# A change to a kernel

A Trainium2 kernel in raw Bass. Each change is traced through the code before it is run; then its result is given, and at the end why.

## The inputs

From the reference program:

~~~python
D_MODEL = 1024
BATCH = 1
SEQ = 256
DEPTH = 2
DEC_BATCH = 8
DEC_SEQ = 8
PAST_LEN = 1024
PAGE_SIZE = 128
N_META = 16
N_HEADS = 16
N_KV_HEADS = 2
HEAD_DIM = D_MODEL // N_HEADS
GROUP = N_HEADS // N_KV_HEADS
ATT_W = N_HEADS * HEAD_DIM
KV_W = N_KV_HEADS * HEAD_DIM
WINDOW = 128
BLOCK = 128
ATT_SCALE = HEAD_DIM ** -0.5
REC_W = 5 * D_MODEL // 4
REC_BLOCKS = 16
REC_BW = REC_W // REC_BLOCKS
CONV_W = 4
LRU_C = 8.0
D_FF = 3 * D_MODEL
N_EXPERTS = 8
TOP_K = 2
EXPERT_FF = 3 * D_MODEL // 2
N_DENSE = (DEPTH + 1) // 2
N_MOE = DEPTH // 2
IN_SIZES = (ATT_W, KV_W, KV_W, REC_W, REC_W, D_MODEL, D_MODEL)
IN_W = sum(IN_SIZES)
RMS_EPS = 1e-6
kernel_name = 'hybrid_swa_sink_rglru_moe_step'
~~~

The reference program's inputs, by name, type and shape:

~~~text
x_prompt: float32 [1, 256, 1024]
x_sample: float32 [8, 8, 1024]
cache_k: float32 [2, 8, 128, 2, 64]
cache_v: float32 [2, 8, 128, 2, 64]
state_conv: float32 [2, 8, 3, 1280]
state_rglru: float32 [2, 8, 1280]
meta_tokens: float32 [16, 1024]
ln_mix: float32 [2, 1024]
w_in: float32 [2, 1024, 5888]
attn_sinks: float32 [2, 16]
w_conv: float32 [2, 4, 1280]
b_conv: float32 [2, 1280]
w_rg_a: float32 [2, 16, 80, 80]
b_rg_a: float32 [2, 1280]
w_rg_i: float32 [2, 16, 80, 80]
b_rg_i: float32 [2, 1280]
rg_lambda: float32 [2, 1280]
w_att_proj: float32 [2, 1024, 1024]
w_rec_proj: float32 [2, 1280, 1024]
w_out: float32 [2, 1024, 1024]
ln_ffn: float32 [2, 1024]
w_ffn_gate: float32 [1, 1024, 3072]
w_ffn_up: float32 [1, 1024, 3072]
w_ffn_down: float32 [1, 3072, 1024]
w_router: float32 [1, 1024, 8]
b_router: float32 [1, 8]
w_exp_gate: float32 [1, 8, 1024, 1536]
w_exp_up: float32 [1, 8, 1024, 1536]
w_exp_down: float32 [1, 8, 1536, 1024]
ln_final: float32 [1024]
~~~

## The kernel

This version passes the check below. Parts that the changes do not touch are left out, as marked.

~~~python
from contextlib import ExitStack
import numpy as np
import concourse.bass as bass
from concourse import mybir
F32 = mybir.dt.float32
F32R = mybir.dt.float32r
I32 = mybir.dt.int32
U32 = mybir.dt.uint32
ALU = mybir.AluOpType
ACT = mybir.ActivationFunctionType
AX = mybir.AxisListType.X
P = 128
D = 1024
KD = D // P
META, SEQ, SB, SS = 16, 256, 8, 8
TP = META + SEQ
TS = SB * SS
T = TP + TS
WIN = 128
HD = 64
# ... lines 21 to 23 left out
EP = CW - 1 + SS
EXT = CW - 1 + TP + SB * EP
# ... lines 26 to 34 left out
N_IN = 46
# ... lines 36 to 67 left out
OUT = slice(META, T)
# ... lines 69 to 75 left out
ATT_UNITS = [("A", 0), ("B", 0), ("B", 1), ("B", 2), ("A", 1), ("A", 2), ("B", 3), ("B", 4), ("B", 5), ("B", 6), ("B", 7), ("A", 3),
# ... lines 77 to 79 left out
N_PT = 7
# ... lines 81 to 84 left out
ATT_W = {"A": 128, "B": 256, "C": 144, "D": 136}
ATT_N = {"A": 4, "B": 2, "C": 2, "D": 2}
# ... lines 87 to 95 left out
def beside(u):
    return max(w for w in units(series(u)) if side(w) == side(u))
def leads(u):
# ... lines 99 to 104 stand in the diff
    return 6 + side(u), 128 * (place(u) % 3) if series(u) == N_SERIES - 1 else 256 * (place(u) % 2)
CONST_SIZES = [("ident", 128), ("ones", 128), ("mA", 256), ("mB", 256), ("mC", 144), ("mD", 136),
               ("tri", 128), ("iota", 128), ("rank", 24), ("valid", 24)]
# ... lines 108 to 110 left out
    out, at = {}, 0
# ... lines 112 to 122 left out
def build_step(nc, w_mix, w_ffn, w_moe, x_in, consts_in, par_in, misc_in, state_in, kc_in, vc_in,
               o_y, o_kp, o_vp, o_ks, o_vs, o_state):
    with ExitStack() as ctx:
# ... lines 126 to 128 left out
        def at(name, shape, dt, off):
            n = int(np.prod(shape[1:])) * 4
            assert off + n <= 212800, (name, off + n)
            used[name] = (off, off + n)
            return nc.alloc_sbuf_tensor_at(name, shape, dt, offset=base + off)
# ... lines 134 to 142 left out
        qkx = at("qkx", [P, 20, T], F32, 65024)
# ... lines 144 to 149 left out
        xc = at("xc", [P, KR, T], F32, XC_)
        ig = at("ig", [P, KR, T], F32, I_)
        xch = at("xch", [P, KR, T], F32R, 78464)
# ... lines 153 to 158 stand in the diff
        hs = at("hs", [P, KR, T], F32, E_)
        rect = at("rect", [P, KR, T], F32, I_)
        rech = at("rech", [P, KR, T], F32R, R_)
# ... lines 162 to 204 left out
        kc = at("kc", [P, SB, WIN + SS], F32, o); o += 4352
        vc = at("vc", [P, SB, P], F32, o); o += 4096
        vp = at("vp", [P, 3, P], F32, o); o += 1536
# ... lines 208 to 212 left out
        qt = at("qt", [P, (TP - 256 + TS) * 8], F32, o)
# ... lines 214 to 241 left out
        ps = [ctx.enter_context(nc.psum_tensor(f"ps{i}", [P, 512], F32)) for i in range(8)]
        def sem(name):
            return ctx.enter_context(nc.semaphore(name))
# ... lines 245 to 254 left out
        x_added, z_evac = sem("x_added"), sem("z_evac")
        ext_history, ext_ready, conv_saved, xc_split = sem("ext_history"), sem("ext_ready"), sem("conv_saved"), sem("xc_split")
        gate_evac = sem("gate_evac")
# ... lines 258 to 263 stand in the diff
        xc_used, att_hi, att_lo = sem("xc_used"), sem("att_hi"), sem("att_lo")
        ap_post, rp_post, mg_split = sem("ap_post"), sem("rp_post"), sem("mg_split")
        lru_pair, m2_done, m_sqrt = sem("lru_pair"), sem("m2_done"), sem("m_sqrt")
# ... lines 267 to 292 left out
        out_done, kv_out_done, state_out_done = sem("out_done"), sem("kv_out_done"), sem("state_out_done")
# ... lines 294 to 296 left out
        ident, ones = const("ident"), const("ones")
# ... lines 298 to 304 left out
        def samples(t):
            return t[:, :, TP:T].rearrange("p k (b s) -> p k b s", b=SB)
        def kept(l):
            return slice(META if l else 0, T)
        def gain(n):
            return lnf if n == 4 else p_(n // 2, "ln_ffn" if n % 2 else "ln_mix")
        def att_part(u):
            kind, i = ATT_UNITS[u]
            bank, a = out_at(u)
            o = ps[bank][:, a:a + 256]
            if kind == "A":
                return qkx[:, 2 * i:2 * i + 2, 0:P], o[:, 0:256].rearrange("p (k n) -> p k n", k=2)
            if kind == "B":
                return qkx[:, i, P:2 * P], o[:, 0:P]
            if kind == "C":
                return qkx[:, 0:KD, 2 * P:TP], o[:, 0:P].rearrange("p (h s) -> p h s", h=KD)
            first = TP + 2 * SS * i
            return (qkx[:, 0:KD, first:first + 2 * SS].rearrange("p h (b s) -> p h b s", b=2),
# ... lines 323 to 327 left out
        def _(sy):
# ... lines 329 to 337 left out
            def stream(src, c0, first, n):
                with sy.Fori(0, (n - first) // 4) as i:
                    for j in range(4):
                        c = c0 + first + j
                        sy.wait_ge(pe_chunk, i * 4 + (c + 1 - RING))
                        sy.dma_start(raw[slot(c)][:, :], src[i * 4 + (first + j)]).then_inc(raw_loaded[slot(c)], 16)
            def mix(l, first, n):
                c0 = BASE[l]
                stream(w_mix[l], c0, first, C_SIDE)
# ... lines 347 to 380 left out
        def _(pool):
# ... lines 382 to 389 left out
            for l in range(2):
                z0 = N_IN * l
# ... lines 392 to 394 left out
                else:
                    pool.wait_ge(kv_out_done, 16 * 5)
                    pool.wait_ge(pv_mm, NU)
                pool.dma_start(kc[:, :, 0:WIN], kc_in[l]).then_inc(kcache_loaded, 16)
# ... lines 399 to 410 left out
                if l == 0:
                    pool.wait_ge(zero_set, 1)
                    zeros = zero[:, :].unsqueeze(1).to_broadcast([P, D // P, P])
                    pool.dma_start(tok_d[DUMP:DUMP + SLOTS, :].rearrange("p (a f) -> p a f", f=P), zeros).then_inc(tok_written, 16)
                    pool.memset(vp[:, 2, :], 0.0).then_inc(v_zero, 1)
# ... lines 416 to 422 stand in the diff
                if l == 1:
                    pool.wait_ge(state_out_done, 16)
                pool.wait_ge(ext_ready, 2 * (l + 1))
                pool.tensor_copy(stout[:, 0:30].rearrange("p (k j) -> p k j", k=KR), ext[:, :, TP:TP + 3])\
                    .then_inc(conv_saved, 1)
                pool.tensor_copy(stout[:, 30:270].rearrange("p (k b j) -> p k b j", k=KR, b=SB), seqs(ext)[:, :, :, SS:EP])\
                    .then_inc(conv_saved, 1)
                pool.wait_ge(k_ready, l + 1)
                pool.wait_ge(z_evac, z0 + 2)
                pool.dma_start(o_kp[l], qkx[:, 8, TP - WIN:TP]).then_inc(kv_out_done, 16)
                pool.dma_start(o_vp[l], qkx[:, 9, TP - WIN:TP]).then_inc(kv_out_done, 16)
                pool.dma_start(o_ks[l], kc[:, :, SS:WIN + SS]).then_inc(kv_out_done, 16)
# ... lines 435 to 441 stand in the diff
                pool.tensor_copy(stout[:, 280:360].rearrange("p (k b) -> p k b", k=KR),
                                 samples(hs)[:, :, :, SS - 1]).then_inc(h_saved, 1)
# ... lines 444 to 453 left out
            for half, copied in ((0, tok_a), (1, tok_b)):
                for t in range(NT):
                    pool.wait_ge(copied, t + 1)
                    pool.dma_start(tok_d[TR * t:TR * t + TR, 512 * half:512 * half + 512], xt[0:TR, t, 512 * half:512 * half + 512])\
# ... lines 458 to 469 left out
            with pool.Fori(0, n_rounds) as r:
# ... lines 471 to 492 left out
                            pool.dma_start(ysum[0:TR, t, :], ysum_d[TR * t:TR * t + TR, :]).then_inc(ysum_loaded, 16)
                pool.wait_ge(ysum_loaded, r * (16 * NT) + 16 * NT)
# ... lines 495 to 501 stand in the diff
            def copy(out, in_):
                return nc.scalar.activation(out, in_, ACT.Copy)
            def hi(c, i=0, step=0):
# ... lines 505 to 508 left out
                copy(whi[slot(c)][:, :, :], raw[slot(c)][:, :].rearrange("p (k n) -> p k n", n=P)).then_inc(hi_done, 1)
# ... lines 510 to 527 left out
            def second_hi(h):
                act.wait_ge(raw_loaded[1] if h else second_half, 16)
                copy(whi[1][:, 4 * h:4 * h + 4, :], raw[1][:, 512 * h:512 * h + 512].rearrange("p (k n) -> p k n", n=P))\
# ... lines 531 to 548 left out
            for l in range(2):
                c0, u0 = BASE[l], NU * l
                root(2 * l)
                def project(m0, n, tile0):
                    with act.Fori(0, n // 4) as i:
                        for j in range(4):
                            c = c0 + m0 + j
                            hi(c + 2, i, 4)
                            act.wait_ge(pe_chunk, i * 4 + (c + 1))
                            copy(qkx[:, bass.ds(i * 4 + (tile0 + j), 1), kept(l)], ps[c % 2][:, kept(l)]).then_inc(z_evac, 1)
                def exps(u):
# ... lines 560 to 567 stand in the diff
                    act.wait_ge(pt_mm, u0 + u + 1)
                    if u >= N_PT:
                        act.wait_ge(pv_mm, u0 + u - N_PT + 1)
                    src = ps[turn_bank(u)][:, :].rearrange("p (i n) -> p i n", i=4)
                    kind, _ = ATT_UNITS[u]
# ... lines 573 to 581 stand in the diff
                    copy(dst, src).then_inc(o_evac, 1)
                for j in range(N_U):
                    if l:
# ... lines 585 to 589 left out
                    if 1 <= j <= KD:
                        act.wait_ge(nt_done, KD * l + j)
                        copy(xnh[:, j - 1, :], nt[:, j - 1, :]).then_inc(xhi_done, 1)
                    if l == 0 and j == KD + 1:
                        act.wait_ge(c_ready, 1)
                        nc.scalar.activation(sp_e[:, :], sp_e[:, :], ACT.Exp, scale=-1.0).then_inc(sp_exp, 1)
                act.wait_ge(z_evac, N_IN * l + N_U)
                project(N_U, 4, 0)
# ... lines 598 to 608 stand in the diff
                    copy(dst, ps[(c0 + j) % 2][:, kept(l)]).then_inc(z_evac, 1)
                for b in range(N_SERIES + 1):
                    j = C_H + 4 * b
# ... lines 612 to 634 left out
                act.wait_ge(z_evac, N_IN * l + N_Q + N_MG)
                def merge_gates(j):
                    nc.scalar.activation(gates[:, 2 * j:2 * j + 2, kept(l)], gates[:, 2 * j:2 * j + 2, kept(l)], ACT.Sigmoid).then_inc(gates_ready, 1)
                for pair in range(N_G // 2):
                    half, gate = pair // 2, pair % 2
# ... lines 640 to 646 stand in the diff
                        if gate == 0 and i in (0, 4, 1):
                            act.wait_ge(edges_mm, 7 * duo + {0: 1, 4: 2, 1: 3}[i])
                        elif gate == 0 and i == 2:
# ... lines 650 to 659 left out
                def factors(t):
                    k = KR * l + t
                    nc.scalar.activation(asq[:, t, :], rg[:, t, :], ACT.Exp, scale=c2[:, k:k + 1])
                    nc.scalar.activation(mul[:, t, :], rg[:, t, :], ACT.Tanh, scale=cm[:, k:k + 1])
                    ins = nc.scalar.activation(rg[:, t, :], rg[:, t, :], ACT.Exp, scale=c1[:, k:k + 1])
                    if t % 2:
                        ins.then_inc(lru_pair, 1)
                def gelu(a, b):
                    act.wait_ge(z_evac, N_IN * l + N_Q + N_MG + b)
                    nc.scalar.activation(yr[:, a:b, kept(l)], yr[:, a:b, kept(l)], ACT.Gelu_apprx_tanh).then_inc(yr_ready, 1)
                def gelu_out(t):
                    act.wait_ge(pe_chunk, c0 + C_Y + t + 1)
                    nc.scalar.activation(yr[:, t, kept(l)], ps[t % 4][:, kept(l)], ACT.Gelu_apprx_tanh).then_inc(z_evac, 1)
# ... lines 673 to 675 left out
                def att_high(half):
                    part = slice(4 * half, 4 * half + 4)
                    copy(atth[:, part, kept(l)], qkx[:, part, kept(l)]).then_inc(att_hi, 1)
# ... lines 679 to 698 left out
                def rec_high(t):
                    act.wait_ge(rec_ready, KR * l + t + 1)
                    copy(rech[:, t, kept(l)], rect[:, t, kept(l)]).then_inc(rec_hi, 1)
# ... lines 702 to 738 left out
            def mhi(q, r=0):
# ... lines 740 to 742 left out
                copy(mwhi[q % MSPLIT][:, :, :], mraw[q % MRING][:, :].rearrange("p (k n) -> p k n", n=512)).then_inc(mhi_done, 1)
# ... lines 744 to 759 left out
            for t in range(NT):
                copy(xt[0:TR, t, 0:512], ps[TOK_BANK[t]][0:TR, :]).then_inc(tok_a, 1)
            act.wait_ge(tok_mm, KD)
            for t in range(NT):
                copy(xt[0:TR, t, 512:D], ps[TOK_BANK[NT + t]][0:TR, :]).then_inc(tok_b, 1)
            act.wait_ge(top_gap, 1)
            nc.scalar.activation(e2[0:TR, :], dlt[0:TR, :], ACT.Exp).then_inc(top_exp, 1)
# ... lines 767 to 769 left out
            def high_rows(e, f, r):
                act.wait_ge(xt_mm, r * (2 * NE) + (2 * e + f + 1))
                copy(xeh[e % 2][:, 4 * f:4 * f + 4, :], ps[5 + f][:, :].rearrange("p (k n) -> p k n", k=4)).then_inc(xe_hi, 1)
            def expert(e, r):
# ... lines 774 to 780 left out
                for j in range(N_EXP):
# ... lines 782 to 796 left out
                    if j in (12, 24, 30):
                        n = 3 * e + (12, 24, 30).index(j)
                        act.wait_ge(t_mm, r * (3 * NE) + (n + 1))
                        copy(hth[n % 2][:, :, :], ps[4][:, :].rearrange("p (k n) -> p k n", k=4)).then_inc(ht_hi, 1)
                    if not last and j in (24, 25):
                        high_rows(e + 1, j - 24, r)
                    if last and j == 12:
                        act.wait_ge(st_mm, r + 1)
                        copy(selt[:, :], ps[7][:, 0:T]).then_inc(st_evac, 1)
# ... lines 806 to 827 left out
        def _(ve):
# ... lines 829 to 856 left out
            def normal(n, k):
                tokens, root = (OUT, ps[1][:, 0:T - META]) if n == 4 else (slice(0, T), rstd[:, :])
# ... lines 859 to 863 left out
            def softplus(part):
# ... lines 865 to 867 left out
                if part == 0:
# ... lines 869 to 873 left out
                    top, bottom, d = slice(0, 64), slice(64, P), SINK0["D"]
# ... lines 875 to 937 left out
            for l in range(2):
                c0, u0 = BASE[l], NU * l
                for j in range(N_U):
# ... lines 941 to 948 left out
                    v.tensor_tensor(qkx[:, 8 + j, :], ps[j % N_BANKS][:, 0:T], rstd[:, :], ALU.mult).then_inc(z_evac, 1)
# ... lines 950 to 955 left out
                def lines():
                    ve.wait_ge(z_evac, N_IN * l + 12)
                    v.tensor_copy(ext[:, :, 3:3 + TP], qkx[:, 10:20, 0:TP]).then_inc(ext_ready, 1)
                    v.tensor_copy(seqs(ext)[:, :, :, 3:EP],
                                  qkx[:, 10:20, TP:T].rearrange("p k (b s) -> p k b s", b=SB)).then_inc(ext_ready, 1)
                    ve.wait_ge(ext_ready, 2 * (l + 1))
                    ve.wait_ge(ext_history, 2 * (l + 1))
                def conv(t):
                    w = p_(l, "w_conv")
                    lines_in = ((lambda j: ext[:, t, j:j + TP], xc[:, t, 0:TP]), (lambda j: seqs(ext)[:, t, :, j:j + SS], samples(xc)[:, t, :, :]))
# ... lines 966 to 982 left out
                def maxima(u):
                    kind, k = ATT_UNITS[u]
                    n, w, q = ATT_N[kind], ATT_W[kind], place(u)
                    mask = const("m" + kind)
                    s0 = SINK0[kind] + (n * k if kind in "AB" else 0)
# ... lines 988 to 990 left out
                        ve.wait_ge(pt_mm, u0 + u - SERIES + 1)
                    each = n // 2
# ... lines 993 to 999 stand in the diff
                    v.tensor_tensor(dsk[q][:, 0:n], neg[q][:, 0:n], ns, ALU.subtract).then_inc(s_neg, 1)
                def weights(u):
                    kind, _ = ATT_UNITS[u]
                    n, w, q = ATT_N[kind], ATT_W[kind], place(u)
# ... lines 1004 to 1010 stand in the diff
                lines()
                for j in range(13, C_H):
# ... lines 1013 to 1017 left out
                for b in range(N_SERIES + 1):
# ... lines 1019 to 1021 left out
                    if b == 2:
                        ve.wait_ge(z_evac, N_IN * l + N_Q)
                        v.tensor_copy(qt[:, 0:128].rearrange("p (h s) -> p h s", h=KD), qkx[:, 0:8, 256:TP])
                        v.tensor_copy(qt[:, 128:].rearrange("p (b h s) -> p h b s", b=SB, h=KD),
                                      qkx[:, 0:8, TP:T].rearrange("p h (b s) -> p h b s", b=SB)).then_inc(qt_ready, 1)
# ... lines 1027 to 1048 left out
                def states():
                    ve.wait_ge(state_loaded, 16 * (l + 1))
                    first = samples(rg)[:, :, :, 0]
                    step(v.tensor_tensor(h_in[:, :, :], stin[:, 240:320].rearrange("p (k b) -> p k b", k=KR), first, ALU.mult))
                    step(v.memset(first, 0.0))
                def inputs(a, b):
# ... lines 1055 to 1057 left out
                    first = samples(ig)[:, a:b, :, 0]
                    step(v.tensor_tensor(first, first, h_in[:, a:b, :], ALU.add))
                def squares(n):
                    ve.wait_ge(lru_pair, 5 * l + n + 1)
                    pair = slice(2 * n, 2 * n + 2)
# ... lines 1063 to 1069 left out
                for t in range(OWN_GELU):
# ... lines 1071 to 1075 left out
                    v.tensor_copy(yr[:, t, kept(l)], ps[t % 4][:, kept(l)]).then_inc(z_evac, 1)
                    if 1 <= t <= 5:
                        squares(t - 1)
                def rect_(t):
# ... lines 1080 to 1082 left out
                    else:
                        ve.wait_ge(z_evac, N_IN * l + N_Q + N_MG + t + 1)
                    v.tensor_tensor(rect[:, t, kept(l)], hs[:, t, kept(l)], yr[:, t, kept(l)], ALU.mult).then_inc(rec_ready, 1)
                lo(c0 + C_Y + 9)
                for half in range(2):
                    part = slice(4 * half, 4 * half + 4)
                    ve.wait_ge(att_hi, 2 * l + half + 1)
                    v.tensor_tensor(attl[:, part, kept(l)], qkx[:, part, kept(l)], f32(atth[:, part, kept(l)]), ALU.subtract).then_inc(att_lo, 4)
# ... lines 1091 to 1208 left out
            rows = slice(0, TR)
# ... lines 1210 to 1344 left out
        def _(pe):
            mm = nc.tensor.matmul
            def three(out, wh, wl, xh, xl, start, stop):
                mm(out, wh, xh, start=start, stop=False)
                mm(out, wh, xl, start=False, stop=False)
                return mm(out, wl, xh, start=False, stop=stop)
            def sum_squares(n):
                pe.wait_ge(acc_done, (KD - 1) * (n + 1))
                mm(ps[7][:, 0:T], ones, acc[:, :], start=True, stop=True).then_inc(sumsq_done, 1)
# ... lines 1354 to 1368 left out
            def first_chunk():
                for k in range(8):
# ... lines 1371 to 1373 left out
                    ins = mm(ps[0][:, 0:T], raw[0][:, P * k:P * k + P], x[:, k, :], start=k == 0, stop=k == 7)
                ins.then_inc(pe_chunk, 1)
            pe.wait_ge(zero_set, 1)
            for n in range(N_WARM[0]):
                mm(ps[7][:, 0:P], zero[:, :], zero[:, :], start=True, stop=True)
            for l in range(2):
                c0, u0 = BASE[l], NU * l
                for j in range(N_U):
                    if j >= N_BANKS:
                        pe.wait_ge(z_evac, N_IN * l + j - N_BANKS + 1)
# ... lines 1384 to 1390 left out
                pe.wait_ge(xlo_done, KD * (l + 1))
                for j in range(N_U, C_H):
                    pe.wait_ge(z_evac, N_IN * l + j - 1)
# ... lines 1394 to 1408 stand in the diff
                    if u == 0 and l:
                        pe.wait_ge(v_zero, 3)
                    n = SERIES * series(u)
                    if n and leads(u):
                        pe.wait_ge(s_neg, u0 + n)
                        pe.wait_ge(pt_copied, 2 * (u0 + n - 2 + 2 * side(u)))
                    if kind == "A":
                        pe.wait_ge(z_evac, N_IN * l + 12 + 2 * k + 2)
                    elif kind == "B":
                        pe.wait_ge(z_evac, N_IN * l + 12 + k + 1)
                    elif kind == "C":
                        pe.wait_ge(qt_ready, l + 1)
                    elif kind == "D":
                        pe.wait_ge(k_ready, l + 1)
                    for i in range(2):
                        for g in range(2):
                            r = slice(64 * g, 64 * g + 64)
                            bank, a = score_at(u, g)
                            bank = ps[bank][:, a:min(a + 256, 512)]
                            if kind == "A":
                                ins = mm(bank[:, 128 * i:128 * i + 128], qkx[r, 2 * k + i, 0:128], qkx[r, 8, 0:128], start=True, stop=True)
                            elif kind == "D":
                                b = 2 * k + i
                                ins = mm(bank[64 * i:64 * i + 64, 0:ATT_W["D"]], qt[r, 128 + 64 * b:192 + 64 * b], kc[r, b, :], start=True, stop=True)
                            elif i == 0 and kind == "B":
                                ins = mm(bank[:, 0:256], qkx[r, k, 128:256], qkx[r, 8, 0:256], start=True, stop=True)
                            elif i == 0:
                                ins = mm(bank[:, 0:144], qt[r, 0:128], qkx[r, 8, 128:TP], start=True, stop=True)
                    ins.then_inc(s_mm, 1)
                def turn(u):
                    kind, _ = ATT_UNITS[u]
                    q, w = place(u), ATT_W[kind]
                    pe.wait_ge(p_norm, u0 + u + 1)
                    pe.wait_ge(s_neg, u0 + units(series(u))[-1] + 1)
# ... lines 1443 to 1456 stand in the diff
                    q = u % N_PT
                    pe.wait_ge(pt_copied, 2 * (u0 + u + 1))
                    bank, a = out_at(u)
                    n = SERIES * series(u)
                    if u == 0:
                        pe.wait_ge(v_ready, 4 * (l + 1))
                    if n and leads(u):
                        pe.wait_ge(o_evac, u0 + n - 2 + 2 * side(u))
                    if series(u) == N_SERIES - 2 and bank == 7:
                        pe.wait_ge(pt_copied, 2 * (u0 + SERIES * (N_SERIES - 1) + 1))
                    o = ps[bank][:, a:a + 256]
                    for i in range(2):
                        for g in range(2):
                            r = slice(64 * g, 64 * g + 64)
                            if kind == "A":
                                ins = mm(o[r, 128 * i:128 * i + 128], vp[:, 0, r], pt[q][:, 2 * g + i, :], start=True, stop=True)
# ... lines 1473 to 1479 stand in the diff
                            for g in range(2):
                                r = slice(64 * g, 64 * g + 64)
# ... lines 1482 to 1488 stand in the diff
                        turn(u)
                    if b == 1:
# ... lines 1491 to 1497 left out
                    for j in range(C_H + 4 * b, min(C_H + 4 * b + 4, N_Q + N_MG)):
                        pe.wait_ge(z_evac, N_IN * l + j - 1)
                        chunk(c0 + j, ps[j % 2][:, kept(l)], xnh[:, :, kept(l)], xnl[:, :, kept(l)])
                def gate_in(pair, c, i, k, half, start=False, stop=False):
                    tile = GATE_SLOT[i, k]
                    return three(gate_bank(pair, i)[:, 0:T], whi[slot(c)][:, tile, :], wlo[slot(c)][:, tile, :], xch[:, 5 * half + k, :],
                                 xcl[:, 5 * half + k, :], start, stop)
                def gate_edges(pair, low, high, half):
                    for n in range(3):
                        for rows, (c, i, k, start, stop) in ((slice(0, 64), low), (slice(64, P), high)):
                            tile, t = GATE_SLOT[i, k], 5 * half + k
                            w, xin = (wlo if n == 2 else whi)[slot(c)], xcl if n == 1 else xch
                            ins = mm(gate_bank(pair, i)[:, 0:T], w[rows, tile, :], xin[rows, t, :], start=start and n == 0, stop=stop and n == 2)
                    return ins
                def bank_free(pair, i):
# ... lines 1513 to 1517 left out
                    elif pair:
                        pe.wait_ge(z_evac, N_IN * l + N_Q + N_MG)
                    elif i == 4:
                        pe.wait_ge(o_evac, NU * (l + 1) - 2)
                for half in range(2):
                    one, two = 2 * half, 2 * half + 1
                    c, d = c0 + C_G + 2 * one, c0 + C_G + 2 * two
                    done = 7 * (2 * l + half)
                    for i in range(5):
                        if i in (0, 3):
                            pe.wait_ge(lo_done, c + 1 + i // 3)
                        pe.wait_ge(xc_split, KR * l + 5 * half + i + 1)
                        bank_free(one, i)
                        gate_in(one, c + i // 3, i, i, half, start=True)
                    gate_edges(one, (c, 0, 1, False, True), (c, 1, 0, False, False), half).then_inc(edges_mm, 1)
                    gate_edges(one, (c + 1, 3, 4, False, False), (c + 1, 4, 3, False, True), half).then_inc(edges_mm, 1)
                    pe.wait_ge(edges_mm, done + 1)
                    gate_edges(one, (c, 1, 2, False, True), (c, 2, 1, False, False), half).then_inc(edges_mm, 1)
# ... lines 1536 to 1539 left out
                    gate_edges(two, (d, 1, 2, True, False), (d, 2, 1, True, False), half).then_inc(edges_mm, 1)
                    pe.wait_ge(edges_mm, done + 3)
                    gate_edges(one, (c, 2, 3, False, True), (c + 1, 3, 2, False, True), half).then_inc(pe_chunk, 2)
# ... lines 1543 to 1545 left out
                    gate_edges(two, (d + 1, 3, 4, True, False), (d + 1, 4, 3, True, False), half).then_inc(edges_mm, 1)
                    pe.wait_ge(edges_mm, done + 4)
                    gate_edges(two, (d, 0, 1, True, False), (d, 1, 0, False, False), half).then_inc(edges_mm, 1)
                    pe.wait_ge(edges_mm, done + 5)
                    gate_edges(two, (d, 2, 3, False, False), (d + 1, 3, 2, False, False), half).then_inc(edges_mm, 1)
                    for i in range(5):
                        if i in (0, 2):
                            pe.wait_ge(edges_mm, done + (7 if i else 6))
                        ins = gate_in(two, d + i // 3, i, i, half, stop=True)
                        ins.then_inc(*((pe_chunk, 1) if i in (2, 4) else (whole_mm, 1)))
                for m in range(KR):
                    if m < 3:
                        pe.wait_ge(gate_evac, 20 * l + (13, 16, 20)[m])
                    pe.wait_ge(z_evac, N_IN * l + N_Q + N_MG + (m - 1 if m < 2 else max(m - 3, 0)))
                    chunk(c0 + C_Y + m, ps[m % 4][:, kept(l)], xnh[:, :, kept(l)], xnl[:, :, kept(l)])
                for m in range(N_A):
                    if m in (0, 3, 4, 5):
                        pe.wait_ge(z_evac, N_IN * (l + 1) + {0: -3, 3: -2, 4: -1, 5: 0}[m])
# ... lines 1564 to 1578 left out
                def by_tokens(features, weights, stop=False):
                    for t in range(NT):
                        ins = mm(ps[7][0:TR, 9 * t:9 * t + 9], features[:, TR * t:TR * t + TR], weights, start=False, stop=stop and t == NT - 1)
                    return ins
                def products(k):
                    if k == 0:
                        mm(ps[7][0:TR, 0:9 * NT], zero[:, 0:TR], zero[:, 0:9 * NT], start=True, stop=False)
                    pe.wait_ge(x_added, 16 + k + 1)
                    by_tokens(x[:, k, :], wr9[:, k, :])
                def feature_rows(k):
                    pe.wait_ge(xg_done, k + 1)
                    for t in range(NT):
                        ins = nc.tensor.transpose(ps[TOK_BANK[NT * (k // 4) + t]][0:TR, P * (k % 4):P * (k % 4) + P],
                                                  xg[k][:, TR * t:TR * t + TR], ident)
# ... lines 1593 to 1596 left out
                for m in range(N_O):
                    if m >= 2:
                        pe.wait_ge(x_added, 16 * l + m - 1)
                    if l == 1 and m == 0:
                        pe.wait_ge(router_set, 2)
                        mm(ps[6][:, 0:1], const("tri"), ones[:, 0:1], start=True, stop=True).then_inc(iota_mm, 1)
# ... lines 1603 to 1638 left out
            def keep_clock(count):
                for n in range(count):
                    mm(ps[1][:, :], onesr[:, :], mwhi[0][:, n % 2, :], start=True, stop=True)
# ... lines 1642 to 1647 left out
            mm(ps[4][0:TR, 0:24], trir[0:TR, 0:TR], msk[0:TR, 0:24], start=True, stop=False)
            mm(ps[4][0:TR, 8:24], onesr[0:TR, 0:TR], msk[0:TR, 0:16], start=False, stop=False)
            mm(ps[4][0:TR, 16:24], onesr[0:TR, 0:TR], msk[0:TR, 0:8], start=False, stop=True).then_inc(pos_mm, 1)
            for s in range(NT):
                ins = mm(ps[7][0:TR, 128:136], onesr[0:TR, 0:TR], msk[0:TR, NE * s:NE * s + NE], start=s == 0, stop=s == NT - 1)
            ins.then_inc(pos_mm, 1)
            def slot_rows(e, bank=7):
                for t in range(NT):
                    ins = mm(ps[bank][:, 0:NR], sel[0:TR, t, :], rr[0:TR, NR * (NE * t + e):NR * (NE * t + e) + NR],
# ... lines 1657 to 1659 left out
            def chosen_rows(r):
                for f in range(2):
                    pe.wait_ge((tok_a, tok_b)[f], NT)
                    for t in range(NT):
                        pe.wait_ge(sel_built, r * (NT * NE) + t + 1)
                        for k in range(4):
                            at_ = 512 * f + P * k
                            ins = mm(ps[5 + f][:, P * k:P * k + P], xt[0:TR, t, at_:at_ + P], sel[0:TR, t, :].bitcast(F32),
                                     start=t == 0 and k == 0, stop=t == NT - 1 and k == 3)
                    ins.then_inc(xt_mm, 1)
            def turn_rows(e, f, r):
                pe.wait_ge(xe_loaded[e % 2], r * (16 * (NE // 2 - 1 + e % 2)) + 16 * ((e + 1) // 2))
                for k in range(4 * f, 4 * f + 4):
                    ins = nc.tensor.transpose(ps[5 + f][:, P * (k % 4):P * (k % 4) + P], xe[e % 2][:, P * k:P * k + P], ident)
                ins.then_inc(xt_mm, 1)
            def expert(e, r):
                c0 = e * N_EXP
                def passes(j, lhs_h, lhs_l, out, n, start, stop, low_rows=None):
                    hi, lo = mwhi[(c0 + j) % MSPLIT], mwlo[(c0 + j) % MRING]
                    mm(out, lhs_h, hi[:, n, :], start=start, stop=False)
                    mm(out, lhs_h, lo[:, n, :], start=False, stop=False)
                    if low_rows is not None:
                        pe.wait_ge(xe_lo, low_rows)
                    return mm(out, lhs_l, hi[:, n, :], start=False, stop=stop)
                def into(j0, bank):
                    h, l = xeh[e % 2], xel[e % 2]
                    for d in range(4):
                        first = j0 == 0 and d % 2 == 0
                        rows = r * (2 * NE) + (2 * e + d // 2 + 1)
                        if first:
                            pe.wait_ge(xe_hi, rows)
                        pe.wait_ge(mlo_done, r * N_MOE + (c0 + j0 + d + 1))
                        for n in range(2):
                            k = 2 * d + n
                            ins = passes(j0 + d, h[:, k, :], l[:, k, :], ps[bank][:, :], n, k == 0, k == KD - 1,
                                         rows if first and n == 0 else None)
# ... lines 1696 to 1704 left out
                def turn_hidden(n):
# ... lines 1706 to 1708 left out
                    for k in range(4):
                        ins = nc.tensor.transpose(ps[4][:, P * k:P * k + P], eh[:, P * k:P * k + P], ident)
# ... lines 1711 to 1732 left out
                def sums(m):
# ... lines 1734 to 1738 left out
                    for t in range(NT):
                        ins = nc.tensor.transpose(ps[5 + m % 3][:, TR * t:TR * t + TR], ysum[0:TR, t, P * m:P * m + P], ident[0:TR, 0:TR])
# ... lines 1741 to 1755 left out
                if last:
                    pe.wait_ge(idx_ready, r * NE + NE)
                    for t in range(NT):
                        ins = nc.tensor.transpose(ps[7][:, TR * t:TR * t + TR], sel[0:TR, t, :].bitcast(F32), ident[0:TR, 0:TR])
# ... lines 1760 to 1784 left out
                if last:
# ... lines 1786 to 1790 left out
                    for m in range(4):
                        out = ps[SC_BANK[m]][:, OUT]
                        mm(out, yeh[:, P * m:P * m + P], selt[:, OUT], start=True, stop=False)
                        mm(out, yel[:, P * m:P * m + P], selt[:, OUT], start=False, stop=True).then_inc(sc_mm, 1)
                    pe.wait_ge(ye_hi, r * 2 + 2)
                    for m in range(4, KD):
                        mm(ps[SC_BANK[m]][:, OUT], ys[:, P * m:P * m + P], selt[:, OUT].bitcast(F32), start=True, stop=True)\
# ... lines 1798 to 1805 left out
            for k in range(KD):
                pe.wait_ge(sq_done, KD * 4 + k + 1)
                for h in range(4):
                    ins = mm(ps[0][32 * h:32 * h + 32, 0:QUARTER], ones[:, 0:32], sq[:, k, META + QUARTER * h:META + QUARTER * h + QUARTER],
# ... lines 1810 to 1812 left out
            for h in range(4):
                ins = mm(ps[1][:, QUARTER * h:QUARTER * h + QUARTER], ident[:, 32 * h:32 * h + 1].to_broadcast([P, P]), rstd[:, 0:QUARTER], start=True, stop=True)
            ins.then_inc(rstd_spread, 1)
def kernel(**inputs):
# ... lines 1817 to 1829 left out
    def gate_chunks(wa, wi):
# ... lines 1831 to 1837 left out
        for j in range(N_G):
            half, gate, part = j // 4, j // 2 % 2, j % 2
# ... lines 1840 to 1867 left out
    def mask(s, w):
# ... lines 1869 to 1894 left out
    ins = {"w_mix": w_mix, "w_ffn": w_ffn, "w_moe": w_moe, "x_in": x_in, "consts_in": consts, "par_in": par,
           "misc_in": misc, "state_in": state, "kc_in": kc, "vc_in": vc}
# ... lines 1897 to 1915 left out
~~~

## The check

Each version is built for the chip and then run in the instruction-level simulator with its race detector on. The run must end, and the outputs must be finite and agree with the reference within bounds. A version can fail by a data race, a semaphore race, a deadlock, NaN or inf, wrong values, a read of memory that it has not written, or a refusal by the build. The simulator fills memory that was never written with NaN and refuses most reads of bytes that still belong to an earlier tile.

## Change 1, to the kernel above

~~~diff
--- before.py
+++ after.py
@@ -99,6 +99,9 @@
     return all(side(w) != side(u) for w in units(series(u)) if w < u)
 def score_at(u, g):
     return 2 + 2 * side(u) + g, (0, 136, 272, 0, 256)[place(u)] if series(u) == N_SERIES - 1 else 256 * (place(u) % 2)
+def unit_rows(tile, kind):
+    n, w = ATT_N[kind], ATT_W[kind]
+    return tile[:, 0:n * w].rearrange("p (i w) -> p i w" if kind in "AB" else "p (w i) -> p i w", i=n)
 def turn_bank(u):
     return (7, 2, 3, 4, 5)[place(u)] if series(u) == N_SERIES - 1 else 2 + place(u)
 def out_at(u):
@@ -153,6 +156,7 @@
         xcl = at("xcl", [P, KR, T], F32R, E_)
         vnew = at("vnew", [P, SB, P], F32, I_)
         sp = [at(f"sp{i}", [P, 512], F32, I_ + 4096 + 2048 * i) for i in range(SERIES + 1)]
+        vends = at("vends", [P, TP - 256 + TS, 2], F32, 92096)
         pt = [at(f"pt{i}", [P, 4, P], F32, R_ + 2048 * i) for i in range(N_PT)]
         asq = at("asq", [P, KR, T], F32, E_)
         mul = at("mul", [P, KR, T], F32, 78464)
@@ -258,6 +262,7 @@
         kcache_loaded, vcache_loaded, state_loaded = sem("kcache_loaded"), sem("vcache_loaded"), sem("state_loaded")
         qt_ready = sem("qt_ready")
         k_ready, vt_mm, v_ready, v_zero = sem("k_ready"), sem("vt_mm"), sem("v_ready"), sem("v_zero")
+        vends_zero, vends_ready = sem("vends_zero"), sem("vends_ready")
         yr_ready, gates_ready = sem("yr_ready"), sem("gates_ready")
         s_mm, s_neg, p_exp, p_norm = sem("s_mm"), sem("s_neg"), sem("p_exp"), sem("p_norm")
         pt_mm, pt_copied, pv_mm, o_evac = sem("pt_mm"), sem("pt_copied"), sem("pv_mm"), sem("o_evac")
@@ -416,7 +421,13 @@
                 else:
                     pool.memset(qkx[:, 0:KD, 0:META], 0.0).then_inc(v_zero, 1)
                 pool.memset(vnew[:, :, :], 0.0).then_inc(v_zero, 1)
-                pool.wait_ge(z_evac, z0 + 1)
+                pool.memset(vends[:, :, :], 0.0).then_inc(vends_zero, 1)
+                pool.wait_ge(z_evac, z0 + 2)
+                pool.wait_ge(vends_zero, l + 1)
+                for g in range(2):
+                    r = slice(64 * g, 64 * g + 64)
+                    pool.tensor_copy(vends[r, :, g], qkx[r, 9, 256:T]).then_inc(vends_ready, 1)
+                pool.wait_ge(vends_ready, 2 * (l + 1))
                 pool.wait_ge(kcache_loaded, 16 * (l + 1))
                 pool.tensor_copy(kc[:, :, WIN:WIN + SS], qkx[:, 8, TP:T].rearrange("p (b s) -> p b s", b=SB))\
                     .then_inc(k_ready, 1)
@@ -435,7 +446,9 @@
                 pool.wait_ge(vcache_loaded, 16 * (l + 1))
                 pool.dma_start(o_vs[l, 0:WIN - SS], vc[SS:WIN, :, :]).then_inc(kv_out_done, 16)
                 pool.wait_ge(v_ready, 4 * (l + 1))
-                pool.dma_start(o_vs[l, WIN - SS:WIN], vnew[0:SS, :, :]).then_inc(kv_out_done, 16)
+                for g in range(2):
+                    r = slice(64 * g, 64 * g + 64)
+                    pool.dma_start(o_vs[l, WIN - SS:WIN, :, r], vnew[g:2 * SS:2, :, r]).then_inc(kv_out_done, 16)
                 pool.wait_ge(scan_done, KR * (l + 1))
                 pool.tensor_copy(stout[:, 270:280].rearrange("p (k j) -> p k j", k=KR), hs[:, :, TP - 1:TP])\
                     .then_inc(h_saved, 1)
@@ -495,7 +508,7 @@
                 idle(23)
                 pool.wait_ge(pool_passed, r * 24 + 23)
                 idle(24)
-            pool.wait_ge(kv_out_done, 16 * 10)
+            pool.wait_ge(kv_out_done, 16 * 12)
             pool.wait_ge(state_out_done, 16 * 2)
         @block.scalar
         def _(act):
@@ -560,8 +573,9 @@
                     kind, _ = ATT_UNITS[u]
                     n, w, q = ATT_N[kind], ATT_W[kind], place(u)
                     act.wait_ge(s_neg, u0 + u + 1)
+                    rows = unit_rows(sp[q], kind)
                     for i in range(n):
-                        nc.scalar.activation(sp[q][:, i * w:(i + 1) * w], sp[q][:, i * w:(i + 1) * w], ACT.Exp,
+                        nc.scalar.activation(rows[:, i, :], rows[:, i, :], ACT.Exp,
                                              bias=neg[q][:, i:i + 1], accum_out=rsum[q][:, i:i + 1])
                     nc.scalar.activation(esk[q][:, 0:n], dsk[q][:, 0:n], ACT.Exp).then_inc(p_exp, 1)
                 def pt_copy(u):
@@ -573,9 +587,9 @@
                     if kind in "AB":
                         copy(pt[u % N_PT][:, :, :], src).then_inc(pt_copied, 2)
                     else:
-                        few = ATT_W[kind] - P
+                        few = 2 * (ATT_W[kind] - P)
                         copy(pt[u % N_PT][:, 0:2, :], src[:, 0:2, :]).then_inc(pt_copied, 1)
-                        copy(pt[u % N_PT][0:few, 2:4, :], src[0:few, 2:4, :]).then_inc(pt_copied, 1)
+                        copy(pt[u % N_PT][0:few, 2, :], src[0:few, 2, :]).then_inc(pt_copied, 1)
                 def out(u):
                     act.wait_ge(pv_mm, u0 + beside(u) + 1)
                     dst, src = att_part(u)
@@ -598,11 +612,11 @@
                 act.wait_ge(vt_mm, 2 * l + 1)
                 act.wait_ge(v_zero, 2 * (l + 1))
                 copy(vp[:, 0:2, :], ps[6][:, 0:256].rearrange("p (t n) -> p t n", t=2)).then_inc(v_ready, 1)
-                copy(vp[0:TP - 256, 2, :], ps[6][0:TP - 256, 256:384]).then_inc(v_ready, 1)
+                copy(vp[0:2 * (TP - 256), 2, :], ps[6][0:2 * (TP - 256), 256:384]).then_inc(v_ready, 1)
                 def new_rows():
                     act.wait_ge(vt_mm, 2 * l + 2)
                     for n in range(2):
-                        copy(vnew[0:SS, 4 * n:4 * n + 4, :], ps[6 + n][0:SS, :].rearrange("p (b n) -> p b n", b=4)).then_inc(v_ready, 1)
+                        copy(vnew[0:2 * SS, 4 * n:4 * n + 4, :], ps[6 + n][0:2 * SS, :].rearrange("p (b n) -> p b n", b=4)).then_inc(v_ready, 1)
                 def evict(j):
                     act.wait_ge(pe_chunk, c0 + j + 1)
                     dst = qkx[:, j - N_U, kept(l)] if j < N_Q else gates[:, j - N_Q, kept(l)]
@@ -640,7 +654,7 @@
                     dst, bias = (ig, "b_i") if gate else (rg, "b_a")
                     merge_gates(2 * pair)
                     if pair == 1:
-                        act.wait_ge(kv_out_done, 16 * 5 * (l + 1))
+                        act.wait_ge(kv_out_done, 16 * 6 * (l + 1))
                     duo, c = N_G // 4 * l + half, c0 + C_G + 2 * pair
                     for i in GATE_ORDER[gate]:
                         t = 5 * half + i
@@ -993,7 +1007,7 @@
                     for i in range(n):
                         bank, a = score_at(u, i // each)
                         bank, a = ps[bank], a + w * (i % each)
-                        ins = v.tensor_tensor_reduce(sp[q][:, i * w:(i + 1) * w], bank[:, a:a + w], mask[:, 0:w], HD ** -0.5, -3e38,
+                        ins = v.tensor_tensor_reduce(unit_rows(sp[q], kind)[:, i, :], bank[:, a:a + w], mask[:, 0:w], HD ** -0.5, -3e38,
                                                      ALU.add, ALU.max, mx[q][:, i:i + 1])
                     step(ins)
                     step(v.scalar_tensor_tensor(out=neg[q][:, 0:n], in0=mx[q][:, 0:n], scalar=-1.0, in1=ns, op0=ALU.mult, op1=ALU.min))
@@ -1004,7 +1018,7 @@
                     ve.wait_ge(p_exp, u0 + u + 1)
                     step(v.tensor_tensor(rinv[q][:, 0:n], rsum[q][:, 0:n], esk[q][:, 0:n], ALU.add))
                     step(v.reciprocal(rinv[q][:, 0:n], rinv[q][:, 0:n]))
-                    rows = sp[q][:, 0:n * w].rearrange("p (i w) -> p i w", i=n)
+                    rows = unit_rows(sp[q], kind)
                     ins = v.tensor_tensor(rows, rows, rinv[q][:, 0:n].unsqueeze(2).to_broadcast([P, n, w]), ALU.mult)
                     ins.then_inc(p_norm, 1)
                 lo(c0 + 14)
@@ -1394,15 +1408,16 @@
                     chunk(c0 + j, ps[j % 2][:, kept(l)], xnh[:, :, kept(l)], xnl[:, :, kept(l)])
                 pe.wait_ge(z_evac, N_IN * l + 2)
                 vt = qkx[:, 9, :]
-                for t in range(3):
-                    a, b = 128 * t, min(128 * t + 128, TP)
-                    ins = nc.tensor.transpose(ps[6][0:b - a, 128 * t:128 * t + 128], vt[:, a:b], ident)
-                ins.then_inc(vt_mm, 1)
+                for t in range(2):
+                    nc.tensor.transpose(ps[6][:, 128 * t:128 * t + 128], vt[:, 128 * t:128 * t + 128], ident)
+                pe.wait_ge(vends_ready, 2 * (l + 1))
+                nc.tensor.transpose(ps[6][0:2 * (TP - 256), 256:384], vends[:, 0:TP - 256, :].rearrange("p s g -> p (s g)"), ident).then_inc(vt_mm, 1)
                 def turn_new():
                     pe.wait_ge(v_ready, 4 * l + 2)
                     for b in range(SB):
-                        ins = nc.tensor.transpose(ps[6 + b // 4][0:SS, 128 * (b % 4):128 * (b % 4) + 128],
-                                                  vt[:, TP + SS * b:TP + SS * b + SS], ident)
+                        first = TP - 256 + SS * b
+                        ins = nc.tensor.transpose(ps[6 + b // 4][0:2 * SS, 128 * (b % 4):128 * (b % 4) + 128],
+                                                  vends[:, first:first + SS, :].rearrange("p s g -> p (s g)"), ident)
                     ins.then_inc(vt_mm, 1)
                 def scores(u):
                     kind, k = ATT_UNITS[u]
@@ -1443,14 +1458,13 @@
                     if turn_bank(u) == 7:
                         pe.wait_ge(o_evac, u0 + SERIES * (series(u) - 1))
                     turned = ps[turn_bank(u)]
-                    for s in range(4):
-                        if kind in "AB":
-                            out, src = turned[:, 128 * s:128 * s + 128], sp[q][:, 128 * s:128 * s + 128]
-                        else:
-                            n = P if s < 2 else w - P
-                            a = w * (s % 2) + (0 if s < 2 else P)
-                            out, src = turned[0:n, 128 * s:128 * s + 128], sp[q][:, a:a + n]
-                        ins = nc.tensor.transpose(out, src, ident)
+                    if kind in "AB":
+                        for s in range(4):
+                            ins = nc.tensor.transpose(turned[:, 128 * s:128 * s + 128], sp[q][:, 128 * s:128 * s + 128], ident)
+                    else:
+                        for g in range(2):
+                            nc.tensor.transpose(turned[:, 128 * g:128 * g + 128], unit_rows(sp[q], kind)[:, g, 0:P], ident)
+                        ins = nc.tensor.transpose(turned[0:2 * (w - P), 256:384], sp[q][:, 2 * P:2 * w], ident)
                     ins.then_inc(pt_mm, 1)
                 def values(u):
                     kind, k = ATT_UNITS[u]
@@ -1473,7 +1487,7 @@
                             elif kind == "B":
                                 ins = mm(o[r, 0:128], vp[:, i, r], pt[q][:, 2 * g + i, :], start=i == 0, stop=i == 1)
                             elif kind == "C":
-                                ins = mm(o[r, 0:128], vp[:, 1 + i, r], pt[q][:, 2 * i + g, :], start=i == 0, stop=i == 1)
+                                ins = mm(o[r, 0:128], vp[:, 1 + i, r], pt[q][:, 2 if i else g, :], start=i == 0, stop=i == 1)
                         if kind == "D":
                             b = 2 * k + i
                             half = slice(64 * i, 64 * i + 64)
@@ -1482,7 +1496,7 @@
                                 mm(o[r, half], vc[:, b, r], pt[q][:, g, half], start=True, stop=False)
                             for g in range(2):
                                 r = slice(64 * g, 64 * g + 64)
-                                ins = mm(o[r, half], vnew[:, b, r], pt[q][:, 2 + g, half], start=False, stop=True)
+                                ins = mm(o[r, half], vnew[:, b, r], pt[q][:, 2, half], start=False, stop=True)
                     ins.then_inc(pv_mm, 1)
                 for b in range(N_SERIES + 2):
                     for u in units(b - 1):
~~~

### Trace

1. Hunks in order.
   - `unit_rows` is a view of `sp[q]`: block order for A/B, interleaved `(w i)` for C/D.
   - `vends` is [P, 80, 2] F32 at 92096. `vends_zero` and `vends_ready` are new semaphores.
   - Pool zeroes `vends`, waits for `z_evac` z0+2, and copies `qkx` row 9 into it by halves.
   - The last `o_vs` DMA becomes two; the closing wait on `kv_out_done` goes from 16\*10 to 16\*12.
   - ACT `exps` uses the view. `pt_copy` copies one tail tile with `few` doubled.
   - `vp[.,2,.]` gets 32 rows and `vnew` 16 rows. ACT's `kv_out_done` wait goes to 16\*6\*(l+1).
   - DVE `maxima` and `weights` use the view.
   - PE: the v transposes, `turn_new`, `turn` and the C/D lines of `values`.

2. Shapes. TP = 272, T = 336, so `vends` has 16+64 = 80 positions, 640 bytes, ending at 92736. `qkx` starts at 65024 and takes 20\*336\*4 = 26880, ending at 91904; `xch` and `mul` end there too. `vends` therefore clears all three. E_, I_, R_, XC_ and the tiles laid out by `o` are not printed, so an overlap with those cannot be decided. The end is far below 212800.

3. Is `vends` fully written before PE reads it? `pool.memset(vends[:, :, :], 0.0)` covers everything, then `pool.wait_ge(vends_zero, l + 1)`, then `vends[r, :, g]` from `qkx[r, 9, 256:T]`, 64 partitions by 80 columns. Row 9 is j=1 of `qkx[:, 8 + j, :]`, the second `z_evac` of the layer, so z0+2 is the correct value. PE waits `vends_ready` 2\*(l+1), both copies. The Pool copies stay on their own partitions, and the wait on the memset covers the skill's warning that consecutive Pool instructions are no barrier. Both operands are SBUF, so GpSimd may use them.

4. WAR in layer 1: can the memset overtake layer 0's PE reads? For l=1 Pool has passed `pool.wait_ge(pv_mm, NU)`. PE's `turn_new` transposes feed `v_ready`, which the last D units need, and the Trainium skill's TensorE page says matmuls complete in program order. So these reads are over. `qkx` row 9 is rewritten by DVE in layer 1 only after the layer-0 copy, since PE's transposes waited on `vends_ready` and all later work follows.

5. Deadlock? PE now needs Pool's copies before `vt_mm`. Pool needs `z_evac` z0+2, already met when PE gets there, and the waits before the memset. ACT already required `v_zero` 2\*(l+1), which comes from the `vnew` memset just before, ahead of its `vp` copy. So no new cycle arises; `kcache_loaded` now stands after the `vends` copies.

6. Row layout. The transpose of `vends[:, 0:16, :]` as `p (s g)` puts row 2s+g at features 64g..64g+63 and zero elsewhere. The out is `ps[6][0:32, 256:384]`, and ACT copies those same 32 rows. `s` and `g` are adjacent with strides 2 and 1, so the merge is contiguous. `turn_new`: b=0 uses positions 16..23, b=7 uses 72..79; rows 0:16 are written and 0:16 copied.

7. `unit_rows` for C: 2\*144 = 288 columns, element 2w+i. For D it is 272. Both fit 512. DVE's write, ACT's in-place Exp and DVE's normalising all use the same view, so i means the same throughout. `each` = 1, so i = g. The step of two elements is along the partition, legal.

8. `turn`: for g, 128 columns with step 2 are transposed into `turned` tile g. The tail `sp[q][:, 2 * P:2 * w]` has 32 (C) or 16 (D) columns, index 2s+g, into rows 0:32 or 0:16 of tile 2. `few` = 2\*16 = 32 or 2\*8 = 16 matches, and `src[0:few, 2, :]` reads only written PSUM. `pt_copied` still rises by 1+1 = 2. All operands are F32, and `ident` is too.

9. `values`, C, i=1: `vp[:, 2, r]` has nonzero features r only on rows of its own g, so rows 2s+g of tile 2 give the wanted sum and the other group's rows multiply exact zeros. i=0 uses `pt[q][:, g, :]`, the first 128 keys. D: `vnew[:, b, r]` with `pt[q][:, 2, half]` selects likewise; columns `half` pick the sequence.

   Can stale rows above `few` in tile 2 be NaN? Units 0 to 6 are all A or B in the printed order and fill every one of the 7 `pt` slots whole, so they hold finite data; `vp` above row 32 and `vnew` above row 16 are zero by their memsets. The product is zero.

10. The DMA `vnew[g:2 * SS:2, :, r]` to `o_vs[l, WIN - SS:WIN, :, r]`: source 8 partitions (g, g+2, ..., g+14) by 8 by 64, destination 8 by 8 by 64. Row 2s+g carries group g's features, so the two DMAs cover disjoint halves with correct values. The partition step sits in dim 0, which is where the skill's DMA page takes partitions from. The wait `v_ready` 4\*(l+1) precedes both.

11. `kv_out_done` now gets six increments of 16 a layer: kp, vp, ks, two for v new, one for v old. ACT's 96 and 192 and the final 192 agree. But Pool's line at l=1 stays `pool.wait_ge(kv_out_done, 16 * 5)`. Can 80 be met with one DMA, say `o_ks` reading `kc`, still running as `kc_in` overwrites it? Before it reaches l=1, Pool executes `pool.wait_ge(scan_done, KR * (l + 1))` for l=0. All ten scans need `ig`, which ACT writes in pair 1 only after `act.wait_ge(kv_out_done, 16 * 6 * (l + 1))`, value 96. So before Pool reaches the 80 wait all six are complete, ordered through ACT and DVE. Layer 1's increments come later from Pool itself. The stale constant is slack and orders nothing that is missing; which five DMAs come first no longer matters.

12. `vnew` and `ig` share I_. Pair 0 is gate 0, writing `rg`; pair 1 writes `ig` after 96, so both halves of the new-v DMA have finished reading. PE reads of `vnew` are under the unchanged `o_evac` and gate waits.

13. PSUM banks: ps[6] columns 256:384 now receive 32 rows instead of 16, under the same `z_evac` and `v_ready` guards. `turn_new` overwrites ps[6] only after `v_ready` 4l+2, both copies. Only rows grow, and the banks are the same.

14. Weighing: the layout is consistent from scores through values, and counts match except the 80, which closes through `scan_done`. What stays open is what else lies at 92096 in the lines left out, and whether the semaphore check treats the slack wait as ambiguous. The riskiest new access is the layer-1 memset of `vends`, closed against its PE readers by `pool.wait_ge(pv_mm, NU)`. The forecast is a pass.

Verdict before the run: it passes the check (chance of passing: 73 in 100).

### Result

The version passed the check. It also gave the right result on a Trainium2 chip.

## Why change 1 passed

A near version failed with a data race:

~~~text
RaceCondition: Serialization hazard (Pool instruction with Q7 core 0 reading SBUF partitions 64-79 then Pool instruction with Q7 core 4 reading SBUF partitions 64-79): the earlier instruction is Pool instruction #23 and engine Pool is only synchronized with Pool instructions through #21 when the current instruction issues; two Q7 cores both reading, or both writing, the same 16 SBUF partitions at the same time can corrupt data and hang the Pool engine (seen on trn2 hardware). Make the Pool engine wait for the earlier instruction's completion before it issues the current one.
Earlier instruction:
[cut]
~~~

From that version to this one:

~~~diff
--- before.py
+++ after.py
@@ -428,4 +428,5 @@
                     r = slice(64 * g, 64 * g + 64)
                     pool.tensor_copy(vends[r, :, g], qkx[r, 9, 256:T]).then_inc(vends_ready, 1)
+                pool.wait_ge(vends_ready, 2 * (l + 1))
                 pool.wait_ge(kcache_loaded, 16 * (l + 1))
                 pool.tensor_copy(kc[:, :, WIN:WIN + SS], qkx[:, 8, TP:T].rearrange("p (b s) -> p b s", b=SB))\
~~~

The change could most easily have broken on the Pool queue, where two half-partition copies, `pool.tensor_copy(vends[r, :, g], qkx[r, 9, 256:T])`, are followed by a full-partition copy, `pool.tensor_copy(kc[:, :, WIN:WIN + SS], ...)`.

The g=1 copy starts at partition 64. By the settled rule that Q7 cores count from the operand's start partition, core 0 serves partitions 64-79 there. In the `kc` copy, which starts at 0, core 4 serves 64-79. The message states the governing rule: two cores both reading, or both writing, the same 16 partitions at once can corrupt data and hang Pool.

`pool.wait_ge(vends_ready, 2 * (l + 1))` keeps it right: both copies must complete before the `kc` copy issues. The near version differs only by lacking this line. Its message names core 0, then core 4, both reading SBUF partitions 64-79. The pair is likely the g=1 copy and the `kc` copy; the earlier instruction's text is cut. The remaining `pool.wait_ge(kcache_loaded, 16 * (l + 1))` waits on a DMA, not on Pool's own copies.

On the other side, `pool.wait_ge(vends_zero, l + 1)` makes the full-partition memset of `vends` complete before the halves are written.

The trace in hindsight. The forecast was right, but the trace missed the main risk. Step 3 looked at the new Pool copies and their memset; no step asked what Pool's `vends_ready` wait protects.

Step 3 is false in "The Pool copies stay on their own partitions, and the wait on the memset covers": each copy does stay on its 64 partitions, but the core serving 64-79 changes from 0 to 4 at the `kc` copy, and the memset wait does not order that pair; the `vends_ready` wait does.

Step 11 closes the unchanged 16 * 5 wait soundly through `scan_done` and ACT's 96. Step 2's possible overlap at 92096 and step 14's slack-wait doubt rested on unseen lines or checker behaviour; the pass settles both for the check.

To carry over. When a Pool compute instruction starting at a partition other than 0 is added, check each neighbouring Pool instruction with another start partition for shared 16-partition groups, and find the completion wait between them.
